# A change to a kernel

A Trainium2 kernel in raw Bass. Each change is traced through the code before it is run; then its result is given, and at the end why.

## The inputs

From the reference program:

~~~python
D_MODEL = 2048
BATCH = 1
SEQ = 256
DEPTH = 2
D_CONV = 512
D_HGRN = 768
D_RET = 768
D_MIX = D_CONV + D_HGRN + D_RET
CONV_WIDTH = 31
HGRN_HEAD_DIM = 128
HGRN_HEADS = D_HGRN // HGRN_HEAD_DIM
RET_HEAD_DIM = 128
RET_HEADS = D_RET // RET_HEAD_DIM
CHUNK = 64
D_FF = 4 * D_MODEL
ROPE_BASE = 10000.0
LN_EPS = 1e-5
DEEPNORM_ALPHA = (2.0 * DEPTH) ** 0.25
DEEPNORM_BETA = (8.0 * DEPTH) ** -0.25
SPLITS = (D_CONV, D_CONV,
          D_HGRN, D_HGRN, D_HGRN, D_HGRN,
          D_RET, D_RET, D_RET, D_RET)
D_IN = sum(SPLITS)
HEAD_DIM = 128
GRID_W = 64
NA_HEADS = 6
NA_WIN_H = 8
NA_WIN_W = 16
DN_HEADS = 6
DN_CONV = 5
DN_CHUNK = 64
MEM_HEADS = 4
MEM_LEN = 256
DIFF_HEADS = 6
DIFF_VDIM = 2 * HEAD_DIM
Q_BLOCK = 128
ROPE_THETA = 10000.0
EPS = 1e-6
N_EVEN = (DEPTH + 1) // 2
N_ODD = DEPTH // 2
NA_W = NA_HEADS * HEAD_DIM
DN_W = DN_HEADS * HEAD_DIM
MEM_W = MEM_HEADS * HEAD_DIM
DIFF_W = DIFF_HEADS * DIFF_VDIM
MIX_W = NA_W + DN_W + MEM_W
def setup_inputs(seed=0):
    out = dict(first_inputs(seed))
    for name, value in second_inputs(seed + 1).items():
        if name != "x":
            out[name + "_2"] = value
    return out
def setup_inputs(seed=0):
    import zlib
    import numpy as np
    out = dict(_drawn_inputs(seed))
    spreads = {}
    factors = {'b_dw': 5.812,
     'conv_ln_g': 8.0,
     'conv_ln_b': 8.0,
     'hgrn_lb': 8.0,
     'hgrn_norm_g': 8.0,
     'ret_gn_g': 8.0,
     'ret_gn_b': 8.0,
     'mem_norm_g_2': 8.0,
     'na_q_norm_2': 8.0,
     'na_k_norm_2': 8.0,
     'na_rpb_2': 8.0,
     'dn_dt_bias_2': 8.0,
     'dn_out_norm_2': 3.271,
     'e_mem_q_norm_2': 8.0,
     'e_mem_k_norm_2': 8.0,
     'df_q_norm_2': 7.211,
     'df_k_norm_2': 8.0,
     'df_subln_2': 12.714,
     'o_mem_q_norm_2': 8.0,
     'o_mem_k_norm_2': 8.0}
    for name, (base, spread) in spreads.items():
        noise = np.random.default_rng([zlib.crc32(name.encode()), seed]).standard_normal(out[name].shape)
        drawn = base * np.exp(spread * noise) if base else spread * noise
        out[name] = __import__('jax').numpy.asarray(drawn.astype(out[name].dtype))
    for name, factor in factors.items():
        out[name] = (out[name] * factor).astype(out[name].dtype)
    return out
~~~

## The kernel

This version passes the check below. Parts that the changes do not touch are left out, as marked.

~~~python
import math
import numpy as np
import concourse.bass as bass
from concourse import mybir
F32 = mybir.dt.float32
F32R = mybir.dt.float32r
I32 = mybir.dt.int32
ACT = mybir.ActivationFunctionType
ALU = mybir.AluOpType
AX_X = mybir.AxisListType.X
P = 128
SEQ = 256
TT = SEQ // P
D = 2048
KT = D // P
NC = 512
# ... lines 17 to 19 left out
HD = 128
HALF = HD // 2
HW = HEADS * HD
CONV_C = 512
CONV_W = 31
D_IN = 2 * CONV_C + 8 * HW
# ... lines 26 to 28 left out
BLOCKS = 8
KB = KT // BLOCKS
AHEAD = 6
class Count:
    def __init__(self, sem, made=0):
        self.sem = sem
        self.made = self.first = made
        self.seen = {}
    def up(self, n=1):
        self.made += n
        return self.sem, n
    def now(self):
        return self.sem, self.made
    def next(self, who, n=1):
        self.seen[who] = self.seen.get(who, self.first) + n
        return self.sem, self.seen[who]
# ... lines 45 to 77 left out
        "c_pairs": np.ascontiguousarray((lev + lev.transpose(2, 1, 0)).reshape(P, 7 * P)),
    }
def set_up(nc, dram, out):
    k = Core()
    k.nc, k.dram, k.out = nc, dram, out
    k.at = {}
    def sb(name, address, shape, dtype=F32):
        size = 4 * int(np.prod(shape[1:]))
        return nc.alloc_sbuf_tensor_at("sb_" + name, shape, dtype, offset=base + address)
    def small(name, shape, dtype=F32):
        at = k.small
        k.small += (4 * int(np.prod(shape[1:])) + 31) // 32 * 32
        assert k.small <= k.small_end, name
        return sb(name, at, shape, dtype)
    k.sb, k.sb_small = sb, small
    K = 1024
    base = k.base = 33 * 512
    k.raw = sb("raw", 0, [P, BLOCKS, KB, NC])
    k.w_lo = sb("w_lo", 0, [P, BLOCKS, KB, NC], F32R)
    k.w_hi = sb("w_hi", 32 * K, [P, BLOCKS, KB, NC], F32R)
    k.x = sb("x", 64 * K, [P, TT, D])
    k.a_hi = sb("a_hi", 80 * K, [P, KT, SEQ], F32R)
    k.a_lo = sb("a_lo", 96 * K, [P, KT, SEQ], F32R)
    k.scratch = 80 * K
    k.p0 = 112 * K
    k.proj = sb("proj", k.p0, [P, TT, D_IN])
    k.f_hi = sb("f_hi", k.p0, [P, KT, SEQ], F32R)
    k.f_lo = sb("f_lo", k.p0 + 16 * K, [P, KT, SEQ], F32R)
    k.relu = sb("relu", k.p0 + 32 * K, [P, 2, TT, NC])
    k.relu2 = sb("relu2", k.p0 + 40 * K, [P, 2, TT, NC])
    t0 = 168 * K
    k.square = sb("square", t0, [P, 4, P])
    k.ident, k.tri, k.tri_t, k.ones = (k.square[:, n, :] for n in range(4))
    k.small, k.small_end = t0 + 2 * K, t0 + 4 * K
    k.stats = small("stats", [P, TT, D // NC, 6])
    k.mv = small("mv", [P, TT, 2])
    k.rstd = small("rstd", [P, TT])
    k.eps = small("eps", [P, 2])
    k.warm = small("warm", [P, 1])
    k.mixer_small = k.small
    k.cos = sb("cos", t0 + 4 * K, [P, TT, HALF])
    k.sin = sb("sin", t0 + 4 * K + 512, [P, TT, HALF])
    k.inv_freq = sb("inv_freq", t0 + 33 * K, [P, HALF])
    k.turns = sb("turns", t0 + 33 * K + 256, [P, TT, HALF])
    k.pos_i = sb("pos_i", t0 + 33 * K + 768, [P, TT], I32)
    k.pos_f = sb("pos_f", t0 + 33 * K + 800, [P, TT])
    k.gain = sb("gain", t0 + 5 * K, [P, D])
    k.shift = sb("shift", t0 + 13 * K, [P, D])
    k.t1 = t0 + 5 * K
    k.t2 = t0 + 21 * K
    k.ps_unit = nc.alloc_psum_tensor("ps_unit", [P, 2, TT, NC], F32)
    k.ps = nc.alloc_psum_tensor("ps_mix", [P, 4, NC], F32)
    def count(*names):
        return (Count(nc.alloc_semaphore(name)) for name in names)
    def later(made, *earlier):
        for old in earlier:
            k.taken_over.append((old, made))
        return (Count(old.sem, made) for old in earlier)
    k.count, k.later, k.taken_over = count, later, []
    k.raw_ready = [nc.alloc_semaphore(f"raw_ready{j}") for j in range(BLOCKS)]
    k.hi_ready = nc.alloc_semaphore("hi_ready")
    k.lo_ready = nc.alloc_semaphore("lo_ready")
    k.block_done = nc.alloc_semaphore("block_done")
    k.evacuated = nc.alloc_semaphore("evacuated")
    k.block0 = dict.fromkeys(("sp", "act", "dve", "pe", "pool"), 0)
    k.relu2_ready = nc.alloc_semaphore("relu2_ready")
    k.f_turned = nc.alloc_semaphore("f_turned")
    k.f_lo_ready = nc.alloc_semaphore("f_lo_ready")
# ... lines 146 to 152 stand in the diff
    return k
def sp_units(sp, k, weights, units, column=0):
    first = k.block0["sp"]
    k.block0["sp"] += units * BLOCKS
# ... lines 157 to 162 stand in the diff
        sp.wait_ge(k.block_done, b0 + (s * BLOCKS + j + 1))
        sp.dma_start(k.raw[:, j], w[:, KB * j:KB * (j + 1), bass.ds(column, NC)]).then_inc(k.raw_ready[j], 16)
def act_split(act, k, b0, c):
    j = c % BLOCKS
    act.wait_ge(k.raw_ready[j], b0 * 2 + 16 * (c // BLOCKS + 1))
    k.nc.scalar.activation(k.w_hi[:, j], k.raw[:, j], ACT.Copy).then_inc(k.hi_ready, 1)
def dve_split(dve, k, b0, c):
    j = c % BLOCKS
    dve.wait_ge(k.hi_ready, b0 + (c + 1))
    k.nc.vector.tensor_tensor(k.w_lo[:, j], k.raw[:, j], k.w_hi[:, j].bitcast(F32), ALU.subtract).then_inc(k.lo_ready, 1)
def pe_block(pe, k, b0, c, hi, lo):
    s, j = c // BLOCKS % 2, c % BLOCKS
    if j == 0:
        pe.wait_ge(k.evacuated, b0 + (c + BLOCKS))
    pe.wait_ge(k.lo_ready, b0 + (c + 1))
    for n in range(KB):
        kt = KB * j + n
        for t in range(TT):
            tokens = slice(t * P, (t + 1) * P)
            acc = k.ps_unit[:, s, t, :]
            w_hi, w_lo = k.w_hi[:, j, n, :], k.w_lo[:, j, n, :]
            k.nc.tensor.matmul(acc, hi[:, kt, tokens], w_hi, start=kt == 0, stop=False)
            k.nc.tensor.matmul(acc, hi[:, kt, tokens], w_lo, start=False, stop=False)
            last = k.nc.tensor.matmul(acc, lo[:, kt, tokens], w_hi, start=False, stop=kt == KT - 1)
    last.then_inc(k.block_done, 1)
def pe_units(pe, k, units, tile=None):
    first = k.block0["pe"]
    k.block0["pe"] += units * BLOCKS
    pairs = units // 2
    if tile:
        pe_turn_start(pe, k, tile)
        for c in range(2 * BLOCKS):
            if c < BLOCKS:
                pe_turn_step(pe, k, tile, c)
            pe_block(pe, k, first, c, k.a_hi, k.a_lo)
        first += 2 * BLOCKS
        pairs -= 1
    if pairs:
        with pe.Fori(0, pairs) as i:
            for c in range(2 * BLOCKS):
                pe_block(pe, k, i * (2 * BLOCKS) + first, c, k.a_hi, k.a_lo)
def split_units(eng, k, who, split, units, take=None, last=False):
    first = k.block0[who]
    k.block0[who] += units * BLOCKS
    pairs = units // 2
    def pair(b0, i, ending):
        for s in range(2):
            for c in range(AHEAD, AHEAD + BLOCKS):
                if take and c == AHEAD + BLOCKS - 1:
                    take(b0, s, i)
                if not (ending and s == 1 and c >= BLOCKS):
                    split(eng, k, b0, s * BLOCKS + c)
    loops = pairs - 1 if last else pairs
    if loops:
        with eng.Fori(0, loops) as i:
            pair(i * (2 * BLOCKS) + first, i, False)
    if last:
        pair(first + loops * 2 * BLOCKS, loops, True)
def no_blocks(n):
    pass
class Meanwhile:
    def __init__(self, eng, k, who, block, units, take=None):
        self.eng, self.k, self.block, self.take = eng, k, block, take
        self.ahead = 0 if who == "pe" else AHEAD
        self.first = k.block0[who]
        k.block0[who] += units * BLOCKS
        self.done, self.blocks = 0, units * BLOCKS
# ... lines 230 to 245 left out
def wait_unit(eng, k, b0, s):
    eng.wait_ge(k.block_done, b0 + (s + 2) * BLOCKS)
def act_take_proj(act, k, column=0):
    def take(b0, s, i):
        wait_unit(act, k, b0, s)
        k.nc.scalar.activation(k.proj[:, :, bass.ds(i * (2 * NC) + (column + s * NC), NC)], k.ps_unit[:, s],
# ... lines 252 to 257 left out
def residual(dve, k, b0, u, chunk):
    wait_unit(dve, k, b0, u)
    cols = bass.ds(chunk * NC, NC)
    k.nc.vector.tensor_tensor(k.x[:, :, cols], k.x[:, :, cols], k.ps_unit[:, u % 2],
                              ALU.add).then_inc(k.evacuated, BLOCKS)
    dve.wait_ge(k.evacuated, b0 + (u + 3) * BLOCKS)
    for t in range(TT):
        last = k.nc.vector.bn_stats(k.stats[:, t, bass.ds(chunk, 1), :].rearrange("p c s -> p (c s)"), k.x[:, t, cols])
    last.then_inc(k.stats_ready, 1)
def pe_turn_bank(pe, k, tile, g):
    pe.wait_ge(*k.turn_source.next("pe"))
    if g >= 4:
        pe.wait_ge(*k.turn_lo.next("pe bank"))
    bank = k.ps[:, g % 4, :].rearrange("p (a s) -> p a s", a=KB)
    for n in range(KB):
        for t in range(TT):
            last = k.nc.tensor.transpose(bank[:, n, t * P:(t + 1) * P], tile(KB * g + n, t), k.ident)
# ... lines 275 to 287 left out
def act_turn_bank(act, k, g):
    act.wait_ge(*k.turned.next("act"))
    k.nc.scalar.activation(k.a_hi[:, KB * g:KB * (g + 1), :],
                           k.ps[:, g % 4, :].rearrange("p (a s) -> p a s", a=KB), ACT.Copy).then_inc(*k.turn_hi.up())
def act_turn(act, k):
    for g in range(BLOCKS):
        act_turn_bank(act, k, g)
def dve_turn_bank(dve, k, g):
    dve.wait_ge(*k.turn_hi.next("dve"))
    part = slice(KB * g, KB * (g + 1))
    k.nc.vector.tensor_tensor(k.a_lo[:, part, :], k.ps[:, g % 4, :].rearrange("p (a s) -> p a s", a=KB),
                              k.a_hi[:, part, :].bitcast(F32), ALU.subtract).then_inc(*k.turn_lo.up())
def dve_turn_behind(dve, k):
    def after(chunk):
        banks = range(2 * chunk - 2, 2 * chunk) if chunk else ()
        for g in (*banks, *((6, 7) if chunk == D // NC - 1 else ())):
            dve_turn_bank(dve, k, g)
    return after
def dve_turn(dve, k):
    for g in range(BLOCKS):
        dve_turn_bank(dve, k, g)
def pool_rows(pool, k, *rows):
    for row, to in zip(rows, (k.gain, k.shift)):
        pool.dma_start(to[:], row.partition_broadcast(P)).then_inc(*k.row_in.up(16))
def no_step(chunk):
    pass
def dve_layer_norm(dve, k, units, done, run=no_blocks, after=no_step):
# ... lines 315 to 322 left out
    v.reciprocal(k.rstd[:], k.rstd[:]).then_inc(*k.dve_step.up())
    dve.wait_ge(*k.row_in.next("dve", 32))
    dve.wait_ge(*k.dve_step.now())
    for c in range(D // NC):
        cols = slice(c * NC, (c + 1) * NC)
        for t in range(TT):
            last = v.scalar_tensor_tensor(k.x[:, t, cols], k.x[:, t, cols], k.mv[:, t, 0:1], k.gain[:, cols],
# ... lines 330 to 333 left out
        for t in range(TT):
            last = v.scalar_tensor_tensor(k.x[:, t, cols], k.x[:, t, cols], k.rstd[:, t:t + 1], k.shift[:, cols],
# ... lines 336 to 341 left out
def act_layer_norm(act, k):
    act_sqrt_table(k)
    act.wait_ge(*k.aggregated.next("act"))
    k.nc.scalar.activation(k.rstd[:], k.mv[:, :, 1], ACT.Sqrt, bias=k.eps[:, 0:1]).then_inc(*k.root.up())
# ... lines 346 to 349 left out
FF_GROUPS = D_FF // D
FF_UNITS = 2 * (D // NC)
def sp_feed_forward(sp, k, w1, w2):
    first = k.block0["sp"]
    k.block0["sp"] += FF_GROUPS * FF_UNITS * BLOCKS
    w2_groups = w2.rearrange("(q kt p) n -> p q kt n", kt=KT, p=P)
    w1_rows = w1.rearrange("(kt p) n -> p kt n", p=P)
    with sp.Fori(0, FF_GROUPS) as q:
        b0 = q * (FF_UNITS * BLOCKS) + first
        for u in range(FF_UNITS):
            for j in range(BLOCKS):
                rows = slice(KB * j, KB * (j + 1))
                if u < 4:
                    src = w1_rows[:, rows, bass.ds(q * D + u * NC, NC)]
                else:
                    src = w2_groups[:, bass.ds(q, 1), rows, (u - 4) * NC:(u - 3) * NC].rearrange("p q kt n -> p (q kt) n")
                sp.wait_ge(k.block_done, b0 + (u * BLOCKS + j + 1))
                sp.dma_start(k.raw[:, j], src).then_inc(k.raw_ready[j], 16)
def pe_feed_forward(pe, k, layer, tile, between=None):
    first = k.block0["pe"]
    k.block0["pe"] += FF_GROUPS * FF_UNITS * BLOCKS
    done = layer * FF_GROUPS * 4
    def turn(n, u):
        pe.wait_ge(k.relu2_ready, n + (u + 3))
        pe.wait_ge(k.f_lo_ready, n + (u + 1))
        for kt in range(4):
            bank = k.ps[:, 2 * (u % 2) + kt // 2, :].rearrange("p (a s) -> p a s", a=2)
            for t in range(TT):
                last = k.nc.tensor.transpose(bank[:, kt % 2, t * P:(t + 1) * P],
                                             k.relu2[:, u % 2, t, kt * P:(kt + 1) * P], k.ident)
# ... lines 380 to 406 left out
def act_feed_forward(act, k, layer, between=None):
    first = k.block0["act"]
    k.block0["act"] += FF_GROUPS * FF_UNITS * BLOCKS
    done = layer * FF_GROUPS * 4
    def group(q, between=None):
        b0 = q * (FF_UNITS * BLOCKS) + first
        n = q * 4 + done
        for u in range(FF_UNITS):
            for j in range(AHEAD, AHEAD + 4):
                act_split(act, k, b0, u * BLOCKS + j)
                if between:
                    between(u, j - AHEAD)
# ... lines 419 to 422 left out
            for j in range(AHEAD + 4, AHEAD + 8):
                act_split(act, k, b0, u * BLOCKS + j)
                if between:
                    between(u, j - AHEAD)
# ... lines 427 to 434 left out
def pool_feed_forward(pool, k, layer):
    first = k.block0["pool"]
    k.block0["pool"] += FF_GROUPS * FF_UNITS * BLOCKS
# ... lines 438 to 446 left out
def dve_feed_forward(dve, k, layer, between=None):
    first = k.block0["dve"]
    k.block0["dve"] += FF_GROUPS * FF_UNITS * BLOCKS
    done = layer * FF_GROUPS * 4
    def group(q, between=None):
        b0 = q * (FF_UNITS * BLOCKS) + first
        n = q * 4 + done
        for u in range(FF_UNITS):
            for j in range(AHEAD, AHEAD + 4):
                dve_split(dve, k, b0, u * BLOCKS + j)
                if between:
                    between(u, j - AHEAD)
            if 1 <= u <= 4:
                dve.wait_ge(k.f_hi_ready, n + u)
                part = slice(4 * (u - 1), 4 * u)
                k.nc.vector.tensor_tensor(k.f_lo[:, part, :], turned_unit(k, u - 1), k.f_hi[:, part, :].bitcast(F32),
                                          ALU.subtract).then_inc(k.f_lo_ready, 1)
            for j in range(AHEAD + 4, AHEAD + 8):
                if u >= 4 and j == AHEAD + 7:
                    residual(dve, k, b0, u, u - 4)
                dve_split(dve, k, b0, u * BLOCKS + j)
                if between:
                    between(u, j - AHEAD)
# ... lines 470 to 482 left out
def first_mix_tile(k):
    def tile(kt, t):
        at = P * kt if kt < 4 else HQ + P * (kt - 4) if kt < 10 else RQ + P * (kt - 10)
        return k.proj[:, t, at:at + P]
    return tile
def first_buffers(k):
# ... lines 489 to 511 left out
    k.mem = k.sb("mem", t2, [P, TT, D])
    k.mem_gain = k.sb("mem_gain", k.p0 + 48 * K, [P, D])
    k.mem_stats = k.sb_small("mem_stats", [P, TT, D // NC, 6])
# ... lines 515 to 524 left out
    count = k.count
    k.conv_pad, k.conv_gate, k.h_gate, k.h_qsilu, k.r_gate = count("conv_pad", "conv_gate", "h_gate", "h_qsilu", "r_gate")
    k.conv_weights, k.conv_gated, k.conv_turned, k.conv_back, k.conv_var = \
        count("conv_weights", "conv_gated", "conv_turned", "conv_back", "conv_var")
    k.conv_root, k.conv_linear, k.conv_done, k.h_fT, k.h_f_read = \
        count("conv_root", "conv_linear", "conv_done", "h_fT", "h_f_read")
    k.h_kx, k.h_key, k.h_qT, k.h_query, k.h_cumulated = count("h_kx", "h_key", "h_qT", "h_query", "h_cumulated")
    k.h_o, k.h_square, k.h_msq, k.h_root, k.h_gated = count("h_o", "h_square", "h_msq", "h_root", "h_gated")
    k.r_roped, k.r_rope_free, k.r_qT, k.r_q, k.r_kT = count("r_roped", "r_rope_free", "r_qT", "r_q", "r_kT")
    k.r_k, k.r_o, k.r_var, k.r_root, k.r_key_roped = count("r_k", "r_o", "r_var", "r_root", "r_key_roped")
    k.conv_tap, k.h_rel, k.h_decay, k.h_factors, k.h_scores = count("conv_tap", "h_rel", "h_decay", "h_factors", "h_scores")
    k.h_score_kept, k.r_scores, k.r_kept, k.conv_rows_in, k.conv_norm_in = \
        count("h_score_kept", "r_scores", "r_kept", "conv_rows_in", "conv_norm_in")
    k.h_gain_in, k.h_mask_in, k.r_rows_in, k.h_lb_in, k.h_softplus = \
        count("h_gain_in", "h_mask_in", "r_rows_in", "h_lb_in", "h_softplus")
    k.h_softplus2, k.h_delta, k.h_lb_log, k.h_lbT = count("h_softplus2", "h_delta", "h_lb_log", "h_lbT")
# ... lines 541 to 593 left out
        to = k.proj[:, t, CG:CG + (end - first) * P].rearrange("p (n i) -> p n i", n=end - first)
# ... lines 595 to 693 left out
def pe_hgrn(pe, k, l, run):
# ... lines 695 to 718 left out
    for t in range(TT):
        for h in range(HEADS):
            o = scores[:, t * HEADS + h, :]
            v = slice(HI + h * HD, HI + (h + 1) * HD)
# ... lines 723 to 923 left out
def pool_retention(pool, k, l):
# ... lines 925 to 927 left out
    pool.wait_ge(k.evacuated, 2 * BLOCKS + k.block0["pool"] + RV // NC * BLOCKS)
    pool_rotate(pool, k, RQ)
    pool.sem_inc(*k.r_roped.up())
    pool_rotate(pool, k, RK)
    pool.sem_inc(*k.r_key_roped.up())
# ... lines 933 to 936 left out
def pe_retention(pe, k, l, run):
# ... lines 938 to 966 left out
    pe.wait_ge(*run.evacuated((RG - HQ + NC - 1) // NC))
    o = k.ps[:, 0:3, :].rearrange("p b (a e) -> p (b a) e", a=4)
    for t in range(TT):
        for h in range(HEADS):
            v = slice(RV + h * HD, RV + (h + 1) * HD)
# ... lines 972 to 997 left out
def dve_retention(dve, k, l, run):
# ... lines 999 to 1031 left out
    dve.sem_inc(*k.turn_source.up(BLOCKS - HEADS // 2))
# ... lines 1033 to 1038 left out
    for p in range(HEADS // 2):
        y, gate = pairs_at(k.proj, RQ)(p), pairs_at(k.proj, RG)(p)
        v.tensor_tensor(y, y, gate, ALU.mult).then_inc(*k.turn_source.up())
# ... lines 1042 to 1046 left out
MW = MEM_HEADS * HD
# ... lines 1048 to 1060 left out
OQ, OK, OV, OG = (n * DIFF_W for n in range(4))
def second_buffers(k):
# ... lines 1063 to 1067 left out
    k.normed_x = k.sb("normed_x", k.p0, [P, TT, D])
# ... lines 1069 to 1137 left out
    count, later = k.count, k.later
    k.mem_in, k.gw_in, k.even_rows_in, k.dn_pairs_in = \
        count("mem_in", "gw_in", "even_rows_in", "dn_pairs_in")
    k.o_rows_in, k.dn_tv, k.dn_vs_kept, k.dn_s_done, k.dn_s_kept = \
        count("o_rows_in", "dn_tv", "dn_vs_kept", "dn_s_done", "dn_s_kept")
    k.dn_ks, k.dn_ks_kept, k.dn_qs_done, k.dn_qs_kept, k.dn_tv2 = \
        count("dn_ks", "dn_ks_kept", "dn_qs_done", "dn_qs_kept", "dn_tv2")
    k.dn_v2_kept, k.dn_o, k.dn_o_kept, k.dn_osq, k.dn_oms = count("dn_v2_kept", "dn_o", "dn_o_kept", "dn_osq", "dn_oms")
    k.dn_oroot, = count("dn_oroot")
# ... lines 1147 to 1150 left out
    k.na_bias_in, = count("na_bias_in")
# ... lines 1152 to 1160 left out
    k.dn_beta_done, k.dn_g_done, k.dn_cums, k.dn_cum_kept, k.dn_tri_g = \
        count("dn_beta_done", "dn_g_done", "dn_cums", "dn_cum_kept", "dn_tri_g")
    k.dn_row, k.dn_rel, k.dn_decay, k.dn_gate_gained, k.dn_kk = \
        count("dn_row", "dn_rel", "dn_decay", "dn_gate_gained", "dn_kk")
    k.dn_qk_kept, k.dn_off_ready, k.dn_m_done, k.dn_m_kept, k.dn_up_done = \
        count("dn_qk_kept", "dn_off_ready", "dn_m_done", "dn_m_kept", "dn_up_done")
    k.dn_up_kept, k.dn_rows_kept, k.dn_pad, k.dn_it_done, k.dn_it_kept = \
        count("dn_up_kept", "dn_rows_kept", "dn_pad", "dn_it_done", "dn_it_kept")
    k.dn_e, = count("dn_e")
# ... lines 1170 to 1176 left out
    k.d_o, k.d_sq, k.d_y, k.o_root = count("d_o", "d_sq", "d_y", "o_root")
    k.o_scaled, k.heads_rooted = count("o_scaled", "heads_rooted")
    return free
def act_rms(act, k, src, junk):
# ... lines 1181 to 1184 left out
    k.nc.scalar.activation(k.ss[:, :, 1], k.ss[:, :, 0], ACT.Sqrt, scale=1.0 / D, bias=k.eps[:, 1:2])\
# ... lines 1186 to 1201 left out
def dve_rms(dve, k, src, dst, gain, run=no_blocks, after=no_step):
# ... lines 1203 to 1206 left out
    for c in range(D // NC):
        cols = slice(c * NC, (c + 1) * NC)
        for t in range(TT):
            last = v.scalar_tensor_tensor(dst[:, t, cols], src[:, t, cols], k.ss[:, t, 1:2], gain[:, cols],
                                          ALU.mult, ALU.mult)
        last.then_inc(*k.turn_source.up(2))
        run(1)
        after(c)
def dve_memory(dve, k):
# ... lines 1216 to 1219 left out
    def between(u, j):
        c, t = divmod(j, TT)
        cols = slice(c * NC, (c + 1) * NC)
        if u == 1:
            if j == 0:
                dve.wait_ge(*k.mem_in.next("dve", 32))
            ins = v.bn_stats(k.mem_stats[:, t, c, :], k.mem[:, t, cols])
# ... lines 1227 to 1237 left out
        elif u == 4:
            ins = v.scalar_tensor_tensor(k.mem[:, t, cols], k.mem[:, t, cols], k.mem_root[:, t:t + 1], k.mem_gain[:, cols],
                                         ALU.mult, ALU.mult)
            if t == TT - 1:
                ins.then_inc(*k.turn_source.up(2))
        elif u == 5:
            dve_turn_bank(dve, k, j)
    return between
def act_memory(act, k):
    def between(u, j):
# ... lines 1248 to 1250 left out
        elif u == 5:
            act_turn_bank(act, k, j)
    return between
def pe_memory(pe, k):
    def tile(kt, t):
        return k.mem[:, t, kt * P:(kt + 1) * P]
# ... lines 1257 to 1260 left out
def pe_gate_columns(pe, k):
    pe.wait_ge(*k.gw_lo_ready.next("pe"))
    for t in range(TT):
        tokens = slice(t * P, (t + 1) * P)
        out = k.ps[:, t, 0:DN_GATES]
        for kt in range(KT):
            k.nc.tensor.matmul(out, k.a_hi[:, kt, tokens], k.gw_hi[:, kt, :], start=kt == 0, stop=False)
            k.nc.tensor.matmul(out, k.a_hi[:, kt, tokens], k.gw_lo[:, kt, :], start=False, stop=False)
            last = k.nc.tensor.matmul(out, k.a_lo[:, kt, tokens], k.gw_hi[:, kt, :], start=False, stop=kt == KT - 1)
# ... lines 1270 to 1280 left out
def act_take_columns(act, k, columns):
    def take(b0, s, i):
        wait_unit(act, k, b0, s)
        at = columns[2 * i + s]
        k.nc.scalar.activation(k.proj[:, :, at:at + NC], k.ps_unit[:, s], ACT.Copy).then_inc(k.evacuated, BLOCKS)
    return take
def act_take_memory(act, k):
    def take(b0, s, i):
        wait_unit(act, k, b0, s)
        k.nc.scalar.activation(k.kv[:, :, bass.ds(i * (2 * NC) + s * NC, NC)], k.ps_unit[:, s],
                               ACT.Copy).then_inc(k.evacuated, BLOCKS)
    return take
def pe_attention(pe, k, maps, arrays, run=no_blocks, apart=0):
    tensor = k.nc.tensor
    _, att_e, att_t = arrays
    def turn(n):
# ... lines 1297 to 1299 left out
        for t in range(TT):
            for kt in range(TT):
                last = tensor.transpose(k.ps[:, 2, kt * SEQ + t * P:kt * SEQ + (t + 1) * P],
                                        att_e[:, n % 2, t, kt * P:(kt + 1) * P], k.ident)
        last.then_inc(*k.at_t.up())
    def weigh(n):
# ... lines 1306 to 1309 left out
        for t in range(TT):
            for kt in range(TT):
                last = tensor.matmul(k.ps[:, 3, t * HD:(t + 1) * HD], att_t[:, n % 2, kt, t * P:(t + 1) * P], value(kt),
                                     start=kt == 0, stop=kt == TT - 1)
# ... lines 1314 to 1387 left out
def even_maps(k):
    def cols(buffer, at):
        return lambda t: buffer[:, t, at:at + HD]
    maps = [(k.na_t[:, h, :], k.na_t[:, HEADS + h, :], from_last_column(k.na_bias[:, h]),
             cols(k.proj, NV + h * HD), cols(k.proj, NG + h * HD), cols(k.proj, NQ + h * HD)) for h in range(HEADS)]
    m0 = 2 * HEADS
    return maps + [(k.na_t[:, m0 + h, :], k.na_t[:, m0 + MEM_HEADS + h, :], None,
                    cols(k.kv, MW + h * HD), cols(k.proj, MG + h * HD), cols(k.proj, MQ + h * HD))
# ... lines 1396 to 1399 left out
    for to, src in ((k.na_window[:], d["c_window"]), (k.gain_rows[0:1, :], d["na_q_norm_2"]),
                    (k.gain_rows[1:2, :], d["na_k_norm_2"]), (k.gain_rows[2:3, :], d["e_mem_q_norm_2"]),
                    (k.gain_rows[3:4, :], d["e_mem_k_norm_2"]),
                    (k.dn_rate[:], d["dn_a_log_2"].rearrange("a b c -> (a b c)").partition_broadcast(P)),
                    (k.dn_shift[:], d["dn_dt_bias_2"].rearrange("a b c -> (a b c)").partition_broadcast(P)),
                    (k.dn_norm[:], d["dn_out_norm_2"][0].partition_broadcast(P)), (k.dn_rows[:], d["dn_conv_w_2"][0])):
# ... lines 1406 to 1507 left out
def pe_even_inputs(pe, k, run):
# ... lines 1509 to 1528 left out
    for part in range(3):
# ... lines 1530 to 1533 left out
        if part == 0:
# ... lines 1535 to 1537 left out
            for t in range(TT):
                for at, n, square, gates in ((0, HEADS, k.tri, dirs(0)), (HEADS, HEADS, k.tri_t, dirs(1)),
                                             (DIRS, DIRS, k.ones, slice(0, DIRS))):
# ... lines 1541 to 1674 left out
def dirs(d):
    return slice(d * HEADS, (d + 1) * HEADS)
def late(d):
    return slice((1 - d) * P, (2 - d) * P)
# ... lines 1679 to 1702 left out
        to = k.proj[:, t, MG:MG + (end - first) * P].rearrange("p (n i) -> p n i", n=end - first)
# ... lines 1704 to 1760 left out
def pe_delta(pe, k):
# ... lines 1762 to 1771 left out
    for t in range(TT):
# ... lines 1773 to 1780 left out
        tokens = slice(t * P, (t + 1) * P)
        for x, which in ((0, 1), (2, 0)):
            for h in range(HEADS):
                last = tensor.matmul(key_products(k, t)[:, x + h // 4, h % 4 * P:(h % 4 + 1) * P], k.dn_t[:, 1, h, tokens],
                                     k.dn_t[:, which, h, tokens], start=True, stop=True)
# ... lines 1786 to 1790 left out
    def group(count, kept, g, left, right, turn=False):
# ... lines 1792 to 1801 left out
        last.then_inc(*count.up())
# ... lines 1803 to 1853 left out
def dve_delta(dve, k):
# ... lines 1855 to 1863 left out
        at = 2 * g % HEADS
# ... lines 1865 to 1903 left out
    def by_token(to, scale, tile, out=out):
# ... lines 1905 to 1940 left out
    ins.then_inc(*k.turn_source.up(BLOCKS))
def even_mix_tile(k):
    def tile(kt, t):
        at = NQ + P * kt if kt < HEADS else DG + P * (kt - HEADS) if kt < 2 * HEADS else MQ + P * (kt - 2 * HEADS)
# ... lines 1945 to 1948 left out
def odd_mem_maps(k):
    def cols(buffer, at):
        return lambda t: buffer[:, t, at:at + HD]
    return [(turned_head(k.proj, MQ, h), turned_head(k.kv, 2 * MW, h), None, cols(k.kv, 3 * MW + h * HD),
             cols(k.proj, MG + h * HD), cols(k.proj, MG + h * HD)) for h in range(MEM_HEADS)]
# ... lines 1954 to 1957 left out
    for to, src in ((k.o_rope[:], rope), (k.o_lam_rows[:], lam),
                    (k.o_gain[:, 0, :], d["df_q_norm_2"][0].partition_broadcast(P)),
                    (k.o_gain[:, 1, :], d["df_k_norm_2"][0].partition_broadcast(P)),
                    (k.o_gain[:, 2, :], d["o_mem_q_norm_2"][0].partition_broadcast(P)),
                    (k.o_gain[:, 3, :], d["o_mem_k_norm_2"][0].partition_broadcast(P)),
                    (k.o_subln[:], d["df_subln_2"][0].partition_broadcast(P))):
        pool.dma_start(to, src).then_inc(*k.o_rows_in.up(16))
def rotate_in_place(own, k, which, at, step, tiles=range(TT), run=no_blocks):
# ... lines 1966 to 1996 left out
def act_odd_attention(act, k, run):
# ... lines 1998 to 2055 left out
    for h in range(0, HEADS, 2):
        cols = k.proj[:, :, OG + h * 2 * HD:OG + (h + 2) * 2 * HD]
        a.activation(cols, cols, ACT.Silu).then_inc(*k.o_gate_done.up())
# ... lines 2059 to 2069 left out
def pe_odd_attention(pe, k, run):
# ... lines 2071 to 2085 left out
    for n in range(HEADS + 2):
# ... lines 2087 to 2095 left out
        if 1 <= n <= HEADS:
# ... lines 2097 to 2099 left out
            for t in range(TT):
                for kt in range(TT):
                    last = tensor.transpose(k.ps[:, 2, kt * SEQ + t * P:kt * SEQ + (t + 1) * P],
                                            k.att_e[:, (n - 1) % 2, t, kt * P:(kt + 1) * P], k.ident)
            last.then_inc(*k.d_t.up())
        if n >= 2:
# ... lines 2106 to 2111 left out
            for t in range(TT):
                for kt in range(TT):
                    last = tensor.matmul(k.ps[:, 3, t * 2 * HD:(t + 1) * 2 * HD], k.att_t[:, h % 2, kt, t * P:(t + 1) * P],
                                         k.proj[:, kt, OV + h * 2 * HD:OV + (h + 1) * 2 * HD], start=kt == 0, stop=kt == TT - 1)
# ... lines 2116 to 2119 left out
def dve_odd_attention(dve, k, run):
# ... lines 2121 to 2128 left out
    for which in range(2):
# ... lines 2130 to 2160 left out
    dve_divide(dve, k, SS_K, DIFF_MAPS)
    scale_heads(k, k.proj, OK, DIFF_MAPS, SS_K, 1).then_inc(*k.o_scaled.up())
    step(scale_heads(k, k.proj, OK, DIFF_MAPS, SS_K, 0))
    run(2)
    rotate_in_place(v, k, 1, OK, step, tiles=(0,), run=run).then_inc(*k.o_keys.up())
    run(71 - run.done)
    for n in range(HEADS + 2):
        run(2)
        if 1 <= n <= HEADS:
            m = 2 * (n - 1)
            e0, e1 = k.att_e[:, (n - 1) % 2], k.att_s[:, (n - 1) % 2]
            dve.wait_ge(*k.d_e.next("dve"))
            step(v.reciprocal(k.att_sum[:, m:m + 2, :], k.att_sum[:, m:m + 2, :]))
            step(v.tensor_scalar(k.att_sum[:, m + 1, :], k.att_sum[:, m + 1, :], k.lam[:, 2:3], None, ALU.mult))
            for t in range(TT):
                last = v.tensor_scalar(e1[:, t, :], e1[:, t, :], k.att_sum[:, m + 1, t:t + 1], None, ALU.mult)
            step(last)
            for t in range(TT):
                last = v.scalar_tensor_tensor(e0[:, t, :], e0[:, t, :], k.att_sum[:, m, t:t + 1], e1[:, t, :],
                                              ALU.mult, ALU.subtract)
            last.then_inc(*k.d_a.up())
        run(1)
        if n < HEADS:
            dve.wait_ge(*k.d_s.next("dve"))
            v.tensor_reduce(k.att_max[:, 2 * n:2 * n + 2, :], k.ps[:, 0:2, :].rearrange("p m (t s) -> p m t s", t=TT),
                            AX_X, ALU.max, negate=True).then_inc(*k.d_max.up())
        if n >= 2:
            h = n - 2
            dve.wait_ge(*k.d_sq.next("dve"))
            v.tensor_tensor(k.proj[:, :, OV + h * 2 * HD:OV + (h + 1) * 2 * HD], k.ps[:, 3, :].rearrange("p (t e) -> p t e", t=TT),
                            k.o_subln[:].unsqueeze(1).to_broadcast([P, TT, 2 * HD]), ALU.mult).then_inc(*k.d_y.up())
    dve.wait_ge(*k.o_root.next("dve"))
    step(v.reciprocal(k.o_ss[:], k.o_ss[:]))
    step(v.tensor_scalar(k.o_ss[:], k.o_ss[:], 1.0 - LAM_INIT, None, ALU.mult))
    run.rest()
    dve.wait_ge(*k.d_y.now())
    for h in range(HEADS):
        if h % 2 == 0:
            dve.wait_ge(*k.o_gate_done.next("dve"))
        cols = slice(h * 2 * HD, (h + 1) * 2 * HD)
        for t in range(TT):
            y, gate = k.proj[:, t, OV:OV + DIFF_W][:, cols], k.proj[:, t, OG:OG + DIFF_W][:, cols]
            last = v.scalar_tensor_tensor(y, y, k.o_ss[:, t, h:h + 1], gate, ALU.mult, ALU.mult)
        last.then_inc(*k.turn_source.up(1 + (BLOCKS - HEADS) * (h == HEADS - 1)))
def odd_mix_tile(k):
    def tile(kt, t):
        at = OV + P * kt if kt < DIFF_MAPS else MG + P * (kt - DIFF_MAPS)
        return k.proj[:, t, at:at + P]
    return tile
CONV_UNITS = 2 * CONV_C // NC
IN_UNITS, OUT_UNITS, MEM_UNITS = D_IN // NC, D // NC, 4 * MW // NC
ODD_UNITS = 4 * DIFF_W // NC
DELTA_UNITS = 4 * HW // NC
FIRST_SUMS = DEPTH * (OUT_UNITS + FF_GROUPS * OUT_UNITS)
EVEN_COLUMNS = [MQ, MG, 0, NC, 2 * NC, 5 * NC, 4 * NC, 3 * NC]
def x_tile(k):
    return lambda kt, t: k.x[:, t, kt * P:(kt + 1) * P]
def rows_tile(buffer):
    return lambda kt, t: buffer[:, t, kt * P:(kt + 1) * P]
def tokens(ap):
    return ap.rearrange("(t p) d -> p t d", p=P)
def two_blocks_kernel(nc, dram, out):
    k = set_up(nc, dram, out)
    first_buffers(k)
    second_buffers(k)
    d = dram
    with nc.Block() as block:
# ... lines 2228 to 2236 stand in the diff
            sp_units(sp, k, d["o_w_mem_kv_2"][0], MEM_UNITS // 2)
            sp_units(sp, k, d["e_w_in_2"][0], DELTA_UNITS, DQ)
            for at in EVEN_COLUMNS:
                sp_unit(sp, k, d["e_w_in_2"][0], 0, k.block0["sp"], 0, at if at < MQ else at + W_MEM - MQ)
                k.block0["sp"] += BLOCKS
            sp_units(sp, k, d["e_w_out_2"][0], OUT_UNITS)
            sp_units(sp, k, d["o_w_in_2"][0], IN_UNITS - ODD_UNITS, MQ)
            sp_units(sp, k, d["o_w_in_2"][0], ODD_UNITS)
            sp_units(sp, k, d["o_w_out_2"][0], OUT_UNITS)
            for c in range(OUT_UNITS):
                sp.wait_ge(k.stats_ready, FIRST_SUMS + OUT_UNITS + c + 1)
                cols = slice(c * NC, (c + 1) * NC)
                sp.dma_start(tokens(k.out[0])[:, :, cols], k.x[:, :, cols]).then_inc(*k.stored.up(16))
            sp.wait_ge(*k.stored.now())
        @block.gpsimd
        def _(pool):
            pool.sem_inc(k.relu2_ready, 2)
            nc.gpsimd.memset(k.eps[:, 0:1], LN_EPS)
            nc.gpsimd.memset(k.eps[:, 1:2], EPS).then_inc(*k.eps_set.up())
            with nc.allow_non_contiguous_dma(reason="positions"):
                pool.dma_start(k.pos_i[:], d["positions"].rearrange("a (t p) -> p (a t)", p=P)).then_inc(*k.pos_in.up(16))
            pool.dma_start(k.inv_freq[:], d["c_inv_freq"][0].partition_broadcast(P)).then_inc(*k.pos_in.up(16))
            for l in range(DEPTH):
                if l:
                    pool.wait_ge(*k.turned.next("pool", BLOCKS))
                pool_first_rows(pool, k, l)
                pool_hgrn(pool, k)
                pool_retention(pool, k, l)
                pool.wait_ge(*k.turned.next("pool", BLOCKS if l else 2 * BLOCKS))
                pool_rows(pool, k, d["ln1_g"][l], d["ln1_b"][l])
                pool.wait_ge(*k.turned.next("pool", BLOCKS))
                pool_rows(pool, k, d["ln2_g"][l], d["ln2_b"][l])
                if l == DEPTH - 1:
                    pool.dma_start(k.mem[:], tokens(d["mem_2"][0])).then_inc(*k.mem_in.up(16))
                    pool.dma_start(k.mem_gain[:], d["mem_norm_g_2"].partition_broadcast(P)).then_inc(*k.mem_in.up(16))
                k.block0["pool"] += (IN_UNITS + OUT_UNITS) * BLOCKS
                pool_feed_forward(pool, k, l)
            pool.wait_ge(*k.normed.next("pool", BLOCKS))
            pool_rows(pool, k, d["e_ln_g_2"][0])
            with nc.allow_non_contiguous_dma(reason="24 columns"):
                gates = d["e_w_in_2"][0].rearrange("(kt p) n -> p kt n", p=P)[:, :, W_GATES:W_GATES + DN_GATES]
                pool.dma_start(k.gw_raw[:], gates).then_inc(*k.gw_in.up(16))
            pool.wait_ge(*k.turned.next("pool", 2 * BLOCKS))
            pool_even_rows(pool, k)
            pool_delta(pool, k)
            pool.wait_ge(*k.turned.next("pool", BLOCKS))
            pool_rows(pool, k, d["o_ln_g_2"][0])
            pool.wait_ge(*k.turned.next("pool", BLOCKS))
            pool_odd_rows(pool, k)
            pool_odd_attention(pool, k)
        @block.scalar
# ... lines 2288 to 2296 stand in the diff
                if l == 0:
                    act_positions(act, k)
                act_hgrn(act, k, l, run)
                act_retention(act, k, l, run)
                act_turn(act, k)
                split_units(act, k, "act", act_split, OUT_UNITS)
                act_layer_norm(act, k)
                act_turn(act, k)
                act_feed_forward(act, k, l, act_memory(act, k) if l == DEPTH - 1 else None)
                if l < DEPTH - 1:
                    act_layer_norm(act, k)
            run = Meanwhile(act, k, "act", act_split, MEM_UNITS, act_take_memory(act, k))
            run(1)
            act_layer_norm(act, k)
            run(10)
            act.wait_ge(*k.normed.next("act", BLOCKS))
            act_rms(act, k, k.x, k.normed_x)
            run(6)
            act_gate_split(act, k)
            run.rest()
            act_turn(act, k)
            split_units(act, k, "act", act_split, DELTA_UNITS, act_take_proj(act, k, DQ))
            run = Meanwhile(act, k, "act", act_split, IN_UNITS - DELTA_UNITS, act_take_columns(act, k, EVEN_COLUMNS))
            act_even_inputs(act, k, run)
            act_even_attention(act, k)
            act_delta(act, k)
            act_turn(act, k)
            split_units(act, k, "act", act_split, OUT_UNITS)
            act_root_mean_square(act, k)
            act_turn(act, k)
            split_units(act, k, "act", act_split, IN_UNITS - ODD_UNITS, act_take_proj(act, k, MQ))
            act_odd_attention(act, k, Meanwhile(act, k, "act", act_split, ODD_UNITS, act_take_proj(act, k)))
            act_turn(act, k)
            split_units(act, k, "act", act_split, OUT_UNITS, last=True)
        @block.vector
        def _(dve):
# ... lines 2333 to 2345 stand in the diff
                if l == 0:
                    dve_positions(dve, k)
                dve_conv(dve, k, l, run)
                dve_hgrn(dve, k, l, run)
                dve_retention(dve, k, l, run)
                dve_turn(dve, k)
                split_units(dve, k, "dve", dve_split, OUT_UNITS, dve_take_residual(dve, k))
                dve_layer_norm(dve, k, OUT_UNITS, k.turn_source, after=dve_turn_behind(dve, k))
                dve_scale_residual(dve, k)
                dve_feed_forward(dve, k, l, dve_memory(dve, k) if l == DEPTH - 1 else None)
                if l < DEPTH - 1:
                    dve_layer_norm(dve, k, FF_GROUPS * OUT_UNITS, k.turn_source, after=dve_turn_behind(dve, k))
            run = Meanwhile(dve, k, "dve", dve_split, MEM_UNITS)
            dve_layer_norm(dve, k, FF_GROUPS * OUT_UNITS, k.normed, run)
            run(14 - run.done)
            dve.wait_ge(*k.row_in.next("dve", 16))
            dve_rms(dve, k, k.x, k.normed_x, k.gain, run)
            run(20 - run.done)
            dve_gate_split(dve, k)
            run.rest()
            dve_turn(dve, k)
            split_units(dve, k, "dve", dve_split, DELTA_UNITS)
            dve_gate_columns(dve, k)
            dve_even_inputs(dve, k, Meanwhile(dve, k, "dve", dve_split, IN_UNITS - DELTA_UNITS))
            dve_even_attention(dve, k)
            dve_delta(dve, k)
            dve_turn(dve, k)
            split_units(dve, k, "dve", dve_split, OUT_UNITS, dve_take_residual(dve, k))
            dve.wait_ge(*k.row_in.next("dve", 16))
            dve_mean_square(dve, k, OUT_UNITS)
            dve_rms(dve, k, k.x, k.normed_x, k.gain, after=dve_turn_behind(dve, k))
            split_units(dve, k, "dve", dve_split, IN_UNITS - ODD_UNITS)
            dve_odd_attention(dve, k, Meanwhile(dve, k, "dve", dve_split, ODD_UNITS))
            dve_turn(dve, k)
            split_units(dve, k, "dve", dve_split, OUT_UNITS, dve_take_residual(dve, k), last=True)
        @block.tensor
        def _(pe):
            pe.sem_inc(k.block_done, BLOCKS)
            pe.sem_inc(k.f_turned, 2)
            pe.wait_ge(*k.consts_in.next("pe", 16))
            for l in range(DEPTH):
                pe_units(pe, k, CONV_UNITS, x_tile(k))
                run = Meanwhile(pe, k, "pe", pe_block, IN_UNITS - CONV_UNITS)
                pe_conv(pe, k, l, run)
                pe_hgrn(pe, k, l, run)
                pe_retention(pe, k, l, run)
                pe_units(pe, k, OUT_UNITS, first_mix_tile(k))
                pe_feed_forward(pe, k, l, x_tile(k), pe_memory(pe, k) if l == DEPTH - 1 else None)
            pe_turn_end(pe, k)
            pe_units(pe, k, MEM_UNITS)
            pe_units(pe, k, DELTA_UNITS, rows_tile(k.normed_x))
            pe_gate_columns(pe, k)
            pe_even_inputs(pe, k, Meanwhile(pe, k, "pe", pe_block, IN_UNITS - DELTA_UNITS))
            pe_even_attention(pe, k)
            pe_delta(pe, k)
            pe_units(pe, k, OUT_UNITS, even_mix_tile(k))
            pe_units(pe, k, IN_UNITS - ODD_UNITS, rows_tile(k.normed_x))
            pe_odd_attention(pe, k, Meanwhile(pe, k, "pe", pe_block, ODD_UNITS))
            pe_units(pe, k, OUT_UNITS, odd_mix_tile(k))
    for old, made in k.taken_over:
        assert old.made == made, old.sem
INPUTS = ("x", "positions", "w_in", "w_dw", "b_dw", "conv_ln_g", "conv_ln_b", "hgrn_lb", "hgrn_norm_g", "ret_gn_g", "ret_gn_b",
          "w_out", "ln1_g", "ln1_b", "w_ff1", "w_ff2", "ln2_g", "ln2_b", "mem_2", "mem_norm_g_2", "e_ln_g_2", "e_w_in_2",
          "e_w_mem_kv_2", "e_w_out_2", "na_q_norm_2", "na_k_norm_2", "na_rpb_2", "dn_conv_w_2", "dn_a_log_2", "dn_dt_bias_2",
          "dn_out_norm_2", "e_mem_q_norm_2", "e_mem_k_norm_2", "o_ln_g_2", "o_w_in_2", "o_w_mem_kv_2", "o_w_out_2",
          "df_q_norm_2", "df_k_norm_2", "df_lambda_2", "df_subln_2", "o_mem_q_norm_2", "o_mem_k_norm_2")
def kernel(**inputs):
# ... lines 2413 to 2420 left out
    out = nc.dram_tensor("out_0_dram", (1, SEQ, D), F32, kind="ExternalOutput").ap()
# ... lines 2422 to 2424 left out
~~~

## The check

Each version is built for the chip and then run in the instruction-level simulator with its race detector on. The run must end, and the outputs must be finite and agree with the reference within bounds. A version can fail by a data race, a semaphore race, a deadlock, NaN or inf, wrong values, a read of memory that it has not written, or a refusal by the build. The simulator fills memory that was never written with NaN and refuses most reads of bytes that still belong to an earlier tile. The race detector takes semaphore waits and drains, with what follows from them, as order. Queue order serves between TensorE's matmuls and transposes, except in the row-tile case below; on another engine it does not order a compute instruction's write after an earlier compute instruction's read, whatever the distance. It also counts as data races, when nothing orders them, two engines on one PSUM bank and 32-partition quadrant, reads included; two matmuls from different row tiles of one tiling mode into one bank and quadrant; and two Pool instructions in which different Q7 cores both read or both write the same 16 partitions, the cores being counted from each operand's start partition. A wait on an engine's compute instruction covers its earlier compute instructions. Most reads of SBUF or PSUM bytes last written under another tensor's name are refused, padding included.

## Change 1, to the kernel above

~~~diff
--- before.py
+++ after.py
@@ -146,7 +146,8 @@
     k.f_hi_ready = nc.alloc_semaphore("f_hi_ready")
     k.stats_ready = nc.alloc_semaphore("stats_ready")
     k.stats_units = 0
-    k.consts_in, k.x_in, k.row_in, k.eps_set, k.turn_source = count("consts_in", "x_in", "row_in", "eps_set", "turn_source")
+    k.consts_in, k.row_in, k.eps_set, k.turn_source = count("consts_in", "row_in", "eps_set", "turn_source")
+    k.x_in = [Count(nc.alloc_semaphore(f"x_in{c}")) for c in range(D // NC)]
     k.turned, k.turn_hi, k.turn_lo, k.pos_in, k.angles = count("turned", "turn_hi", "turn_lo", "pos_in", "angles")
     k.rotary, k.aggregated, k.root, k.normed, k.dve_step = count("rotary", "aggregated", "root", "normed", "dve_step")
     k.act_step, k.pool_step, k.stored = count("act_step", "pool_step", "stored")
@@ -157,6 +158,16 @@
     with sp.Fori(0, units // 2) as i:
         for s in range(2):
             sp_unit(sp, k, weights, 0, i * (2 * BLOCKS) + first, s, i * (2 * NC) + (column + s * NC))
+def sp_first_units(sp, k, x, weights):
+    w = weights.rearrange("(kt p) n -> p kt n", p=P)
+    for c in range(CONV_UNITS * BLOCKS):
+        j, at = c % BLOCKS, c // BLOCKS * NC
+        if c % 2 == 0 and c // 2 < D // NC:
+            cols = slice(c // 2 * NC, (c // 2 + 1) * NC)
+            sp.dma_start(k.x[:, :, cols], tokens(x)[:, :, cols]).then_inc(*k.x_in[c // 2].up(16))
+        sp.wait_ge(k.block_done, c + 1)
+        sp.dma_start(k.raw[:, j], w[:, KB * j:KB * (j + 1), at:at + NC]).then_inc(k.raw_ready[j], 16)
+    k.block0["sp"] += CONV_UNITS * BLOCKS
 def sp_unit(sp, k, weights, row, b0, s, column):
     w = weights[row:row + D, :].rearrange("(kt p) n -> p kt n", p=P)
     for j in range(BLOCKS):
@@ -2228,9 +2239,12 @@
         @block.sync
         def _(sp):
             sp.dma_start(k.square[:], d["c_square"].rearrange("p (a b) -> p a b", a=4)).then_inc(*k.consts_in.up(16))
-            sp.dma_start(k.x[:], tokens(d["x"][0])).then_inc(*k.x_in.up(16))
+            sp_first_units(sp, k, d["x"][0], d["w_in"][0])
             for l in range(DEPTH):
-                sp_units(sp, k, d["w_in"][l], IN_UNITS)
+                if l == 0:
+                    sp_units(sp, k, d["w_in"][l], IN_UNITS - CONV_UNITS, CONV_UNITS * NC)
+                else:
+                    sp_units(sp, k, d["w_in"][l], IN_UNITS)
                 sp_units(sp, k, d["w_out"][l], OUT_UNITS)
                 sp_feed_forward(sp, k, d["w_ff1"][l], d["w_ff2"][l])
             sp_units(sp, k, d["e_w_mem_kv_2"][0], MEM_UNITS // 2)
@@ -2288,9 +2302,13 @@
         def _(act):
             for c in range(AHEAD):
                 act_split(act, k, 0, c)
+                act_turn_bank(act, k, c)
+            for g in range(AHEAD, BLOCKS):
+                act_turn_bank(act, k, g)
             act.wait_ge(*k.eps_set.next("act"))
             for l in range(DEPTH):
-                act_turn(act, k)
+                if l:
+                    act_turn(act, k)
                 split_units(act, k, "act", act_split, CONV_UNITS, act_take_proj(act, k))
                 run = Meanwhile(act, k, "act", act_split, IN_UNITS - CONV_UNITS, act_take_proj(act, k, HQ))
                 act_conv(act, k, l, run)
@@ -2333,13 +2351,14 @@
             dve.sem_inc(k.evacuated, 2 * BLOCKS)
             dve.sem_inc(k.f_lo_ready, 2)
             dve.wait_ge(*k.consts_in.next("dve", 16))
-            dve.wait_ge(*k.x_in.next("dve", 16))
-            nc.vector.memset(k.rstd[:], 0.0).then_inc(*k.turn_source.up(BLOCKS))
-            for c in range(AHEAD):
-                dve_split(dve, k, 0, c)
+            for g in range(BLOCKS):
+                if g % 2 == 0:
+                    dve.wait_ge(*k.x_in[g // 2].next("dve", 16))
+                    dve.sem_inc(*k.turn_source.up(2))
+                if g < AHEAD:
+                    dve_split(dve, k, 0, g)
+                dve_turn_bank(dve, k, g)
             for l in range(DEPTH):
-                if l == 0:
-                    dve_turn(dve, k)
                 dve_scale_residual(dve, k)
                 split_units(dve, k, "dve", dve_split, CONV_UNITS)
                 run = Meanwhile(dve, k, "dve", dve_split, IN_UNITS - CONV_UNITS)
~~~

### Trace

1. The diff, hunk by hunk.
 - `set_up`: the single counter `k.x_in` becomes a list of `D // NC` = 4 counters on new semaphores `x_in0..3`; net three more semaphores.
 - New `sp_first_units`: four column DMAs into `k.x`, interleaved with 16 weight DMAs into `k.raw`, on `x_in[c // 2]`, `raw_ready[j]`, `block_done`.
 - SP stream: the whole-x DMA goes; layer 0 calls `sp_units` for the remaining units from column `CONV_UNITS * NC`.
 - ACT stream: six `act_split` calls alternate with `act_turn_bank`; banks 6 and 7 follow; `act_turn` is skipped for l = 0.
 - DVE stream: the memset of `k.rstd` and the one-shot `turn_source.up(BLOCKS)` go; four waits with `sem_inc(up(2))`, six splits and eight turn banks are interleaved; `dve_turn` for l = 0 goes.

2. Names. `count("consts_in", "row_in", "eps_set", "turn_source")` yields four values for four targets. `CONV_UNITS` is a module global defined before `two_blocks_kernel` is called: 2*512/512 = 2. The printed users of `k.x_in` are only SP and DVE, both converted. The lists given to `later` fall in left-out lines, so whether one of them names `k.x_in` cannot be seen. The printed semaphores come to about 137 of the 256 that the Trainium skill gives per core, of which some are reserved; the full total cannot be formed. No failure shows.

3. SP first units. c runs 0..15, j = c % 8, `at` = 0 for c < 8 and 512 after. x chunks go out at c = 0, 2, 4, 6, columns 0-511, 512-1023, 1024-1535, 1536-2047: all of x, each once. The wait is `block_done, c + 1`; PE starts with `pe.sem_inc(k.block_done, BLOCKS)`, so c = 0..7 need at most 8 and pass at once. c = 8 needs 9, that is, PE block 0 done, the last reader of slot 0. c = 15 needs 16, block 7 done. Slot reuse is ordered.

4. Handover to `sp_units`. `block0["sp"]` becomes 16. `IN_UNITS` = 7168/512 = 14, so 12 units remain, an even number: six trips from column 1024. The last trip, i = 5, s = 1, starts at 5*1024 + 1024 + 512 = 6656 and ends at 7168. Its first wait has b0 = 16: 17, block 8 done, which read slot 0 last. Each `raw_ready[j]` stands at 32 after two units, and ACT's next threshold is b0*2 + 16 with b0 = 16, that is, 48. The counts agree, and `block0` for layer 0 totals 14*8 as before.

5. Does PE read any x before it lands? Bank g transposes `tile(KB * g + n, t)` with KB = 2: columns 256g..256g+255. Chunk g//2 covers banks 2(g//2) and the next. DVE does `dve.wait_ge(*k.x_in[g // 2].next("dve", 16))` and then `dve.sem_inc(*k.turn_source.up(2))`. PE bank g waits for g + 1: bank 0 needs 1 and bank 1 needs 2, both given by the first +2; bank 2 needs 3, given only after x_in[1]; bank 7 needs 8, after x_in[3]. The sequencer runs the `sem_inc` after its own wait, and no earlier engine result is published by it. Each x semaphore has one DMA and a wait for the full 16, which the Trainium skill's page on DMA requires. Ordered.

6. Can different increments meet a `turn_source` wait? All printed increments come from DVE, and the first eight counts are four sequencer increments in order. The next ones come after `dve_scale_residual`, in `dve_retention` of layer 0, far beyond bank 7's wait. No ambiguity.

7. ACT and DVE orders. ACT: split 0, turn 0, ..., split 5, turn 5, turn 6, turn 7. DVE: source +2, split 0, turn 0, split 1, turn 1, source +2, split 2, ... split 5, turn 5, source +2, turn 6, turn 7. DVE split g waits `hi_ready` >= g + 1, given by ACT split g, which precedes ACT turn g. DVE turn g waits `turn_hi` g + 1, given by ACT turn g. ACT turn g waits for `turned` g + 1 from PE bank g. No cross-order between these two engines.

8. Can PE close a cycle? The bodies of `pe_turn_start` and `pe_turn_step` are left out, so suppose s banks are turned in the start and bank c + s before block c. Bank g then needs blocks up to g - s - 1: `lo_ready` of g - s, `turn_lo` of about g - s, and for g >= 4 `turn_lo` of g - 3. By the time DVE waits on turn g it has issued splits 0..min(g, 5) and turns 0..g-1, so for s >= 1 every requirement is already on its way. Bank 2 needs source 3, given after DVE turns 0 and 1, which need only banks 0 and 1.

9. The case s = 0 would put bank 7 after block 6, whose split DVE issues only after turn 7. The old streams had the same constraint: six splits, then all eight turns, then split 6 in `split_units`. The given version finishes, so this arrangement is excluded. For blocks 6 and 7, ACT and DVE have finished turn 7 and go into `split_units` at c = 6. No deadlock found.

10. PSUM. `k.ps[:, g % 4]` is one 2 KiB bank. PE writes it, `turned` releases ACT, `turn_hi` releases DVE, and PE's bank g + 4 waits `turn_lo`. Each bank passes through one engine at a time; matmul accumulators lie in `ps_unit`, four other banks. Interleaving splits, which touch SBUF only, changes nothing here.

11. SBUF. Turn g writes a_hi and a_lo parts 2g..2g+1; split g writes w_hi[g] and w_lo[g] over raw[g]. raw and w_lo share bytes 0-32K, w_hi 32K-64K, x 64K-80K, a_hi 80K, a_lo 96K: the adjacent split and turn are disjoint, so neighbours on DVE have no read-after-write. `dve_split` reads raw[g] after `hi_ready`, hence after ACT's read and the DMA. Two SBUF inputs of a split all start at partition 0; the turn has one PSUM input.

12. `dve_scale_residual` comes after DVE turn 7. If it rewrites x, PE's reads must be complete: DVE's `turn_hi` 8 follows ACT's wait on `turned` 8, which follows PE's last transpose. All four x DMAs were waited for too. The chain holds without the removed single wait.

13. The removed memset: was the zero in `k.rstd` read? Its printed job was to carry `turn_source.up(BLOCKS)`. In the printed code `act_layer_norm` writes `k.rstd` in full with Sqrt before `v.reciprocal(k.rstd[:], k.rstd[:])`. `act_sqrt_table` is left out; a separate `k.warm` exists, and ACT waits `eps_set` at the start. Nothing printed reads rstd earlier.

14. ACT banks before `eps_set`: they are `ACT.Copy` with no eps operand, and the wait still precedes the layer loop. Totals of `turned`, `turn_hi`, `turn_lo`, `turn_source` remain eight for the first turn, so Pool's `turned` waits of 2*BLOCKS keep their meaning.

15. Weighing. The riskiest new access is PE's transpose of x while later chunks are still landing; `dve.wait_ge(*k.x_in[g // 2].next("dve", 16))` ahead of each `up(2)` closes it. The interleaving keeps ACT and DVE in matching order, and the memory is disjoint. Remaining doubt lies in the unseen turn helpers, the semaphore total and the `later` lists. The forecast is that the version passes.

Verdict before the run: it passes the check (chance of passing: 88 in 100).

### Result

The version passed the check. It also gave the right result on a Trainium2 chip.

## Why change 1 passed

A near version failed with a semaphore race:

~~~text
SemaphoreRace: DVE (I-5689) waits for semaphore $118 x_in >= 16, which can be met by SP (I-175) (incremented it to 16) and also by SP (I-190) (incremented it to 64): on hardware the wait may pass after either.
~~~

From that version to this one:

~~~diff
--- before.py
+++ after.py
@@ -147,5 +147,6 @@
     k.stats_ready = nc.alloc_semaphore("stats_ready")
     k.stats_units = 0
-    k.consts_in, k.x_in, k.row_in, k.eps_set, k.turn_source = count("consts_in", "x_in", "row_in", "eps_set", "turn_source")
+    k.consts_in, k.row_in, k.eps_set, k.turn_source = count("consts_in", "row_in", "eps_set", "turn_source")
+    k.x_in = [Count(nc.alloc_semaphore(f"x_in{c}")) for c in range(D // NC)]
     k.turned, k.turn_hi, k.turn_lo, k.pos_in, k.angles = count("turned", "turn_hi", "turn_lo", "pos_in", "angles")
     k.rotary, k.aggregated, k.root, k.normed, k.dve_step = count("rotary", "aggregated", "root", "normed", "dve_step")
@@ -160,12 +161,12 @@
 def sp_first_units(sp, k, x, weights):
     w = weights.rearrange("(kt p) n -> p kt n", p=P)
-    for c in range(CONV_UNITS // 2 * BLOCKS):
+    for c in range(CONV_UNITS * BLOCKS):
         j, at = c % BLOCKS, c // BLOCKS * NC
         if c % 2 == 0 and c // 2 < D // NC:
             cols = slice(c // 2 * NC, (c // 2 + 1) * NC)
-            sp.dma_start(k.x[:, :, cols], tokens(x)[:, :, cols]).then_inc(*k.x_in.up(16))
+            sp.dma_start(k.x[:, :, cols], tokens(x)[:, :, cols]).then_inc(*k.x_in[c // 2].up(16))
         sp.wait_ge(k.block_done, c + 1)
         sp.dma_start(k.raw[:, j], w[:, KB * j:KB * (j + 1), at:at + NC]).then_inc(k.raw_ready[j], 16)
-    k.block0["sp"] += CONV_UNITS // 2 * BLOCKS
+    k.block0["sp"] += CONV_UNITS * BLOCKS
 def sp_unit(sp, k, weights, row, b0, s, column):
     w = weights[row:row + D, :].rearrange("(kt p) n -> p kt n", p=P)
@@ -2242,5 +2243,5 @@
             for l in range(DEPTH):
                 if l == 0:
-                    sp_units(sp, k, d["w_in"][l], IN_UNITS - CONV_UNITS // 2, CONV_UNITS // 2 * NC)
+                    sp_units(sp, k, d["w_in"][l], IN_UNITS - CONV_UNITS, CONV_UNITS * NC)
                 else:
                     sp_units(sp, k, d["w_in"][l], IN_UNITS)
@@ -2353,5 +2354,5 @@
             for g in range(BLOCKS):
                 if g % 2 == 0:
-                    dve.wait_ge(*k.x_in.next("dve", 16))
+                    dve.wait_ge(*k.x_in[g // 2].next("dve", 16))
                     dve.sem_inc(*k.turn_source.up(2))
                 if g < AHEAD:
~~~

The change replaces one load of x by four column loads issued by SP at c = 0, 2, 4 and 6. The `block_done` waits between them need at most 6, which PE's opening `pe.sem_inc(k.block_done, BLOCKS)` supplies, so all four can be in flight together. The Trainium skill's page on DMA says that the completions of two DMAs from one engine are not ordered, that each engine's completion adds 1, and that two transfers in flight should not share a semaphore.

The near version shared one: `.then_inc(*k.x_in.up(16))`, with DVE waiting `k.x_in.next("dve", 16)`. Its message says the wait for 16 can be met by I-175, which brings the semaphore to 16, and also by I-190, which brings it to 64. Likely these are the first and the fourth x load; the message names SP, not the lines. A passed wait would not prove that columns 0-511 had landed before `turn_source.up(2)` lets PE transpose them.

Here `k.x_in[c // 2].up(16)` gives each chunk its own semaphore, with one load and one DVE wait for the full 16. The rule is in the message and on the skill page. The other lines that differ raise the units loaded first from one to two: with 13 units left, the near version's `sp_units` would make `units // 2` = 6 trips and load only 12 units, a separate fault which the message does not report and which step 4's even 12 excludes here. The version also gave the right result on a chip.

The trace in hindsight. The forecast was right. Step 5 decided it: "Each x semaphore has one DMA and a wait for the full 16", which is exactly what the near version lacked. Step 6 tested only `turn_source`, which DVE alone raises in the printed lines.

Step 2's "about 137" is off by three for the changed kernel: the printed allocations come to 140 after the change, and 137 before it.

Steps 8 and 9 rested on the left-out `pe_turn_start` and `pe_turn_step`; the pass settles that these streams do not deadlock in the simulator. Steps 2, 12 and 13 leaned on the left-out `later` lists, `dve_scale_residual` and `act_sqrt_table`; the build and the pass settle those doubts for this version.

To carry over. When one load is split into several DMAs that can be in flight together, check that each piece whose arrival is waited for separately has its own semaphore and a wait for the full 16; issue order from one queue does not order their completions.
